# Two transformer-style layers: neighbourhood attention, delta rule, stick-breaking attention, retention, gated merge

A Trainium2 kernel in raw Bass, and a series of changes to it. Each change is traced through the code, then its result is given.

The kernel builds five instruction lists, the `Queue` objects `pe`, `act`, `dve`, `pool` and `sp`, and plays each on its engine at the end. A `put` can name (semaphore, count) tokens in `after`; the ACT, DVE and Pool lists also wait for their own previous counted instruction (each `Stream` keeps its own record of it) unless the put is marked free. Weight tiles arrive through `sp` in four `RAW` slots, ACT and DVE split them into high and low parts in eleven `WH` slots, and PE multiplies them with the staged activations. Head work runs as generators that `pump` steps between projection tiles by a modelled clock, using three `TM` buffers and regions of `WK` handed out by `Area.take`. Copies count 16 on a `Slot` semaphore, and readers wait for the full count.

## The inputs

The reference program's inputs, by name, type and shape:

~~~text
x: float32 [1, 1024, 1024]
norm_w: float32 [1, 1024]
w_in: float32 [1, 1024, 4112]
qk_gain_q: float32 [1, 64]
qk_gain_k: float32 [1, 64]
rpb: float32 [1, 8, 15, 31]
conv_w: float32 [1, 5, 1536]
a_log: float32 [1, 2, 4]
dt_bias: float32 [1, 2, 4]
dn_norm_w: float32 [1, 128]
w_out: float32 [1, 1024, 1024]
norm_gain_2: float32 [1, 1024]
w_in_2: float32 [1, 1024, 10240]
b_merge_2: float32 [1, 2, 1024]
sb_q_gain_2: float32 [1, 128]
sb_k_gain_2: float32 [1, 128]
ret_out_gain_2: float32 [1, 4, 256]
w_branch_sb_2: float32 [1, 1024, 1024]
w_branch_ret_2: float32 [1, 1024, 1024]
w_out_2: float32 [1, 1024, 1024]
~~~

## The kernel

This version passes the check below. Parts that the changes do not touch are left out, as marked.

~~~python
import numpy as np
import concourse.bass as bass
from concourse import mybir
from concourse.alu_op_type import AluOpType as ALU
from contextlib import ExitStack
F32 = mybir.dt.float32
F32R = mybir.dt.float32r
ACT = mybir.ActivationFunctionType
AX = mybir.AxisListType
EPS = 1e-6
NEG = -1.0e30
class Queue:
    def __init__(self, sem, chained, clock, tail):
        self.sem, self.chained = sem, chained
        self.clock, self.tail = clock, tail
        self.n = 0
        self.t = 0.0
        self.own = [0]
        self.seen = {}
        self.items = []
    def put(self, fn, after=(), sig=True, free=False, cost=100.0):
        waits = []
        start = max([self.t] + [self.clock.get((id(m), v), 0.0) for m, v in after])
        self.t = start + cost
        own = [(self.sem, self.own[0])] if self.chained and not free and self.own[0] else []
        for sem, v in [*after, *own]:
            if self.seen.get(id(sem), 0) < v:
                self.seen[id(sem)] = v
                waits.append((sem, v))
        self.items.append((waits, fn, sig))
        if sig:
            self.n += 1
            self.own[0] = self.n
            self.clock[(id(self.sem), self.n)] = self.t + self.tail
        if self.chained:
            self.clock["side"] = max(self.clock.get("side", 0.0), self.t + self.tail)
        return (self.sem, self.n)
    def last(self):
        return (self.sem, self.n)
    def play(self, eng):
        for waits, fn, sig in self.items:
            best = {}
            for sem, v in waits:
                if id(sem) not in best or best[id(sem)][1] < v:
                    best[id(sem)] = (sem, v)
            for sem, v in best.values():
                eng.wait_ge(sem, v)
            ins = fn(eng)
            if sig is True:
                ins.then_inc(self.sem, 1)
            elif sig:
                ins.then_inc(sig, 16)
class Slot:
    def __init__(self, sem):
        self.sem, self.n = sem, 0
    def token(self):
        return (self.sem, self.n)
def build(nc, x, norm_w, w_in, gq, gk, rpb, conv_w, a_log, dt_bias, dn_w, w_out,
          gain2, w_in2, b_merge, sbq, sbk, ret_gain, w_sb, w_ret, w_out2,
          masks, cossin, retmask, retcol, out):
    ctx = ExitStack()
    with ctx:
        def sb(name, shape, dt=F32):
            return ctx.enter_context(nc.sbuf_tensor(name, shape, dt))
        def semaphore(name):
            return ctx.enter_context(nc.semaphore(name))
        def scratch(name, shape):
            return nc.dram_tensor(name, shape, F32, kind="Internal").ap()
# ... lines 69 to 75 left out
        NSLOT = 11
        WH = sb("WH", [128, NSLOT, 1024], F32R)
        NRAW = 4
        RAW = sb("RAW", [128, NRAW, 512])
        TM = sb("TM", [128, 3, 4096])
        WKW = 11184
        WK = sb("WK", [128, WKW])
        PS = ctx.enter_context(nc.psum_tensor("PS", [128, 4096], F32))
        lent = ctx.enter_context(ExitStack())
        HH = lent.enter_context(nc.sbuf_tensor("HH", [128, 8, 1024], F32R))
        HL = lent.enter_context(nc.sbuf_tensor("HL", [128, 8, 1024], F32R))
        def bank(n, w=512, o=0):
            return PS[:, n * 512 + o:n * 512 + o + w]
        clock = {}
        pe = Queue(semaphore("s_pe"), False, clock, 200.0)
        act = Queue(semaphore("s_act"), True, clock, 100.0)
        dve = Queue(semaphore("s_dve"), True, clock, 100.0)
        pool = Queue(semaphore("s_pool"), True, clock, 100.0)
        sp = Queue(semaphore("s_sp"), False, clock, 0.0)
        def width(a):
            n = 1
            for d in a.shape[1:]:
                n *= d
            return n
        slots = []
        def slot(name):
            s = Slot(semaphore(name))
            slots.append(s)
            return s
        def mm(o, l, r, start, stop, after=(), sig=False):
            passes = 2.1 if l.dtype == F32 else 1
            return pe.put(lambda e: e.matmul(o, l, r, start=start, stop=stop), after, sig,
                          cost=passes * max(64, width(r)) / 2.4)
        def tr(o, i, after=(), sig=False):
            p = i.shape[0]
            b = i.base_partition() if callable(i.base_partition) else i.base_partition
            idn = ident[b:b + p, b:b + p] if p < 128 else ident
            return pe.put(lambda e: e.transpose(o, i, idn), after, sig, cost=60)
        def af(o, i, func, after=(), par=False, **kw):
            return act.put(lambda e: e.activation(o, i, func, **kw), after, free=par, cost=70 + 0.83 * width(o))
        def tt(q, o, a, b, op, after=()):
            c = 150 + 160 * width(o) if op == ALU.pow else 70 + (1.04 if q is dve else 2.4) * width(o)
            return q.put(lambda e: e.tensor_tensor(o, a, b, op), after, cost=c)
        def ts(q, o, a, s1, s2, op0, op1=None, after=(), par=False):
            c = 70 + (1.04 if q is dve else 5.0) * width(o)
            if op1 is None:
                return q.put(lambda e: e.tensor_scalar(o, a, s1, None, op0), after, free=par, cost=c)
            return q.put(lambda e: e.tensor_scalar(o, a, s1, s2, op0, op1), after, free=par, cost=c)
        def stt(o, a, s, b, op0, op1, after=()):
            return dve.put(lambda e: e.scalar_tensor_tensor(out=o, in0=a, scalar=s, in1=b, op0=op0, op1=op1), after,
                           cost=70 + 1.04 * width(o))
        def red(o, i, op, after=(), axis=AX.X):
            return dve.put(lambda e: e.tensor_reduce(o, i, axis, op), after, cost=70 + 1.04 * width(i))
        def recip(o, i, after=()):
            return dve.put(lambda e: e.reciprocal(o, i), after, cost=70 + 6.3 * width(o))
        def mset(q, o, v, after=()):
            return q.put(lambda e: e.memset(o, v), after)
        def dma(q, s, o, i, after=()):
            if q is sp:
                sp.put(lambda e: e.dma_start(o, i), after, s.sem)
                sp.n -= 1
            else:
                kept = q.own[0]
                q.put(lambda e: e.dma_start(o, i), after, s.sem)
                q.n -= 1
                q.own[0] = kept
            s.n += 16
            clock[(id(s.sem), s.n)] = q.t + 2000.0 + width(o) * 128 * 4 / 200.0
            return s.token()
        class Area:
            def __init__(self, at, end=WKW):
                self.at, self.end = at, end
            def take(self, n):
                a = self.at
                self.at += n
                assert self.at <= self.end, self.at
                return WK[:, a:a + n]
# ... lines 153 to 164 left out
        c_x = [slot(f"c_x{i}") for i in range(8)]
        def x_load(t):
            dma(sp, c_x[t], TM[:, 1 + t // 4, (t % 4) * 1024:(t % 4 + 1) * 1024], x[t * 128:(t + 1) * 128, :])
        c_const = slot("c_const")
        c_const2 = slot("c_const2")
        x_load(0)
        dma(sp, c_const, ident, masks[0])
        dma(sp, c_const, nw, norm_w)
        dma(pool, c_const2, nw2, gain2)
# ... lines 174 to 177 left out
        dma(pool, c_const2, sk_, sbk)
        t_const, t_const2 = c_const.token(), c_const2.token()
        mset(dve, one, 1.0)
        t_one = mset(dve, half, -0.5)
        def rsqrt(cols, n, after=()):
            a, r = ss[:, cols[0]:cols[1]], rs[:, cols[0]:cols[1]]
            ts(pool, a, a, 1.0 / n, EPS, ALU.mult, ALU.add, after=[*after, t_one])
            return tt(pool, r, a, half.to_broadcast([128, cols[1] - cols[0]]), ALU.pow)
        def seg(w, k):
            return w[k * 128:(k + 1) * 128, :]
# ... lines 188 to 190 left out
        def add_block(width, src, gain=None):
            blocks.append((width, src, gain))
        na_order = ["na0", "na1", "gates", "dn0", "na2", "dn1", "dn2", "na3", "dn3", "dz"]
        for b in na_order:
            n = int(b[-1]) if b[-1].isdigit() else 0
            if b == "gates":
                add_block(16, lambda k: w_in[k * 128:(k + 1) * 128, 4096:4112], nw)
            elif b == "dz":
                add_block(512, lambda k: w_segs[k * 128:(k + 1) * 128, 7, :], nw)
            elif b[:2] == "na":
                add_block(512, lambda k, p=n: w_segs[k * 128:(k + 1) * 128, 0:4, p * 128:(p + 1) * 128], nw)
            else:
                add_block(384, lambda k, h=n: w_segs[k * 128:(k + 1) * 128, 4:7, h * 128:(h + 1) * 128], nw)
        for cb in range(2):
            add_block(512, lambda k, cb=cb: w_out[k * 128:(k + 1) * 128, cb * 512:(cb + 1) * 512])
        sb_order = [0, 1, 2, (0, 0), 3, 4, (0, 1), 5, 6, 7]
        for h in sb_order:
            if isinstance(h, int):
                add_block(512, lambda k, h=h: w2_segs[k * 128:(k + 1) * 128, 0:4, h * 128:(h + 1) * 128], nw2)
            else:
                add_block(512, lambda k, g=h: w2_segs[k * 128:(k + 1) * 128, 8 + g[0], g[1] * 512:(g[1] + 1) * 512], nw2)
        ret_order = [(0, 4), (0, 6), (1, 4), "m0", (1, 6), (2, 4), (2, 6), (3, 4), (3, 6), "m1"]
        for b in ret_order:
            if isinstance(b, str):
                add_block(512, lambda k, c=512 * int(b[1]): w2_segs[k * 128:(k + 1) * 128, 9, c:c + 512], nw2)
            else:
                add_block(512, lambda k, h=b[0], s=b[1]: w2_segs[k * 128:(k + 1) * 128, s:s + 2, h * 256:(h + 1) * 256], nw2)
        for w in (w_sb, w_ret, w_out2):
            for cb in range(2):
                add_block(512, lambda k, w=w, cb=cb: w[k * 128:(k + 1) * 128, cb * 512:(cb + 1) * 512])
        tiles = [(b, k) for b in range(len(blocks)) for k in range(8)]
# ... lines 222 to 239 left out
        def prep_next():
            n = prepped[0]
            if n >= len(tiles):
                return
            b, k = tiles[n]
            width, _, gain = blocks[b]
            r, w = RAW[:, n % NRAW, 0:width], WH[:, n % NSLOT, :]
            arrived = (c_raw[n % NRAW].sem, 16 * (n // NRAW + 1))
            after = [arrived, t_const2 if gain is nw2 else t_const, *wh_free[n % NSLOT]]
            if gain is None:
                hi = af(w[:, 0:width], r, ACT.Copy, after=after, par=True)
                lo = tt(dve, w[:, 512:512 + width], r, w[:, 0:width].bitcast(F32), ALU.subtract, after=[hi])
            else:
                g = gain[:, k:k + 1]
                hi = af(w[:, 0:width], r, ACT.Copy, after=after, par=True, scale=g)
                lo = stt(w[:, 512:512 + width], r, g, w[:, 0:width].bitcast(F32), ALU.mult, ALU.subtract, after=[hi])
            ready[n] = lo
            raw_free[n % NRAW] = [lo]
            prepped[0] += 1
            load_next()
        for _ in range(NRAW):
            load_next()
        x_load(1)
        side = []
        class Stream:
            def __init__(self, gen):
                self.gen, self.wake = gen, 0.0
                self.own = [[q.n] for q in (act, dve, pool)]
# ... lines 268 to 288 left out
        def spawn(g):
            side.append(Stream(g))
        def pump(idle=False):
            ran = [s.step() for s in list(side)]
            if idle and not any(ran):
                later = [s.wake for s in side if s.wake > pe.t]
                assert later, "streams wait for each other"
                pe.t = min(later)
        def drain():
            while side:
                pump(True)
        def fence(but=()):
            marks = [q.last() for q in (pe, act, dve, pool)] + [
                s.token() for s in slots if s.n and s not in c_raw and s not in but]
            marks = [m for m in marks if m[1]]
            return marks
# ... lines 305 to 309 left out
        def next_bank():
            mb[0] += 1
            if ring_banks[mb[0] % len(ring_banks)] == open_bank[0]:
                mb[0] += 1
            return ring_banks[mb[0] % len(ring_banks)]
        def use_banks(banks, after=()):
            for b in banks:
                if b not in ring_banks:
                    mfree[b] = list(after)
            ring_banks[:] = banks
# ... lines 320 to 393 left out
        def staged(t):
            while t not in ht:
                pump(True)
            return [ht[t]]
# ... lines 398 to 400 left out
        use_banks(list(range(6)))
        def norm_in():
            for t in range(8):
                X = TM[:, 1 + t // 4, (t % 4) * 1024:(t % 4 + 1) * 1024]
                s = af(PS[:, 3072:4096], X, ACT.Square, after=[c_x[t].token()], accum_out=ss[:, 112 + t:113 + t])
                r = rsqrt((112 + t, 113 + t), 1024, after=[s])
                a = ts(dve, X, X, rs[:, 112 + t:113 + t], None, ALU.mult, after=[r])
                yield
                tm_free[1] = tm_free[2] = [to_stationary(t, X, [a])]
                yield "next"
        spawn(norm_in())
        for i_ in range(8):
            pe.t += 1000.0
            pump()
            prep_next()
            if i_ >= 3:
                x_load(i_ - 1)
        x_load(7)
        ts(dve, naq, naq, 0.125, None, ALU.mult, after=[t_const2])
        t_gain = ts(dve, sq_, sq_, 128.0 ** -0.5, None, ALU.mult)
        DNFIX = WKW - 512 - 1036
        area = Area(DNFIX, WKW - 512)
        tri = area.take(256).rearrange("p (d c) -> p d c", d=2)
        onesq = area.take(128)
        dnw = area.take(128)
        cw = area.take(60).rearrange("p (g j) -> p g j", j=5)
        cst = area.take(16)
        G, g_, beta, kdf, eGL, bg = (area.take(64) for _ in range(6))
        gtmp = area.take(64)
        c_dn = slot("c_dn")
        mset(dve, onesq, 1.0)
        t_dn = (c_dn.sem, 5 * 16)
        area = Area(base, WKW - 512)
        tab = [area.take(23 * 64).rearrange("p (j c) -> p j c", c=64) for _ in range(2)]
        qT = area.take(1024)
        kT = area.take(1024)
        S = [area.take(576) for _ in range(2)]
        PT = [area.take(640) for _ in range(2)]
        acc = area.take(2)
        nm = area.take(2)
        sums = area.take(2)
        rinv = area.take(2)
        sqt = area.take(256)
        stg = [area.take(512) for _ in range(3)]
        assert area.at <= DNFIX
        c_tab = [slot("c_tab0"), slot("c_tab1")]
        c_mix = [slot(f"c_mix{i}") for i in range(3)]
        w_start = []
        tab_free = [[], []]
        def load_table(h):
            T = tab[h % 2]
            tok = None
            for ro in range(2):
                src = rpb[h, 1 - ro:15 - ro, :, :].rearrange("j w c -> w j c")
                tok = dma(pool, c_tab[h % 2], T[ro * 64:(ro + 1) * 64, 0:14, :], src, after=tab_free[h % 2])
            F = T[:, 0:14, :]
            for ro in range(2):
                Fh = T[ro * 64:(ro + 1) * 64, 0:14, :]
                a = pool.put(lambda e, Fh=Fh: e.affine_select(
                    out=Fh[:, :, 0:48], in_=Fh[:, :, 0:48], pattern=[[0, 14], [1, 48]], compare_op=ALU.is_ge,
                    fill=NEG, base=8, channel_multiplier=-1), [tok])
                a = pool.put(lambda e, Fh=Fh: e.affine_select(
                    out=Fh[:, :, 16:64], in_=Fh[:, :, 16:64], pattern=[[0, 14], [-1, 48]], compare_op=ALU.is_ge,
                    fill=NEG, base=7 - 16, channel_multiplier=1))
            a = pool.put(lambda e: e.tensor_copy(T[:, 14:23, :], T[:, 2:11, :]))
            a = mset(pool, T[64:128, 14, :], NEG)
            a = mset(pool, T[0:64, 22, :], NEG)
            return a
        def transposed(dst, src, gain, after, bk, free):
            for g in range(2):
                for j in range(4):
                    tok = tr(bank(bk)[:, j * 128:(j + 1) * 128], src(g * 4 + j), after=[*after, *free], sig=(j == 3))
                if gain is None:
                    free = [af(dst[:, g * 512:(g + 1) * 512], bank(bk), ACT.Copy, after=[tok])]
                else:
                    free = [af(dst[:, g * 512:(g + 1) * 512], bank(bk), ACT.Copy, after=[tok, t_gain], scale=gain)]
                yield free
        def exp_ln_set():
            act.put(lambda e: e.preload_act_table_set("natural_log_exp_and_others"), sig=False, cost=1300)
        def silu_in_place(z, e, after=()):
            a = af(z, z, ACT.Silu, after=after)
            if e:
                exp_ln_set()
            return a
        state = {"pe_na": [[], []], "table": {}}
        done = {}
        def na_side(p, buf, ev):
            B = TM[:, buf, :].rearrange("p (t c) -> p t c", c=512)
            qk = B[:, :, 0:256].rearrange("p t (g d) -> p t g d", d=64)
            c0 = (p % 3) * 32
            r = rsqrt((c0, c0 + 32), 64, after=[ev])
            sc = rs[:, c0:c0 + 32].rearrange("p (t g) -> p t g", g=4)
            for t in range(8):
                a = tt(dve, qk[:, t], qk[:, t], sc[:, t].unsqueeze(2).to_broadcast([128, 4, 64]), ALU.mult, after=[r])
            yield
            while p and not (done.get(("na", p - 1, 0)) and done.get(("na", p - 1, 1))):
                yield "idle"
            free = [*state.get("pt_free0", []), *state["pe_na"][0], *state["pe_na"][1]]
            for dst, o, g in ((qT, 0, naq), (kT, 128, nak)):
                for f in transposed(dst, lambda t, o=o: B[:, t, o:o + 128], g, [a, *w_start], 4, free):
                    free = f
                    yield
            state["pt_free0"] = free
            sz = silu_in_place(B[:, :, 384:512], True, after=[pe.last()])
            state[("qk", p)] = [free[0], sz]
            done[("naqk", p)] = True
        def na_head(p, buf, h):
            B = TM[:, buf, :].rearrange("p (t c) -> p t c", c=512)
# ... lines 509 to 511 left out
            hd = 2 * p + h
            tok_tab = state["table"][hd]
            T = tab[h]
            P = slice(h * 64, h * 64 + 64)
# ... lines 516 to 520 left out
            for i in range(8):
# ... lines 522 to 552 left out
                V = B[:, :, 256 + h * 64:256 + h * 64 + 64]
                O = PS[:, c0 + 896:c0 + 960]
# ... lines 555 to 565 left out
            if hd + 2 < 8:
                state["table"][hd + 2] = load_table(hd + 2)
            state["pe_na"][h] = [pe.last(), o]
            done[("na", p, h)] = True
# ... lines 570 to 574 left out
        def na_consume(buf, p):
            B = TM[:, buf, :].rearrange("p (t c) -> p t c", c=512)
            def f(t, ps, tok):
                a = af(B[:, t, :], ps, ACT.Copy, after=[tok, *tm_free[buf]])
                q = B[:, t, 0:256]
                tt(dve, sqt, q, q, ALU.mult, after=[a, *w_start])
                c0 = (p % 3) * 32 + t * 4
                red(ss[:, c0:c0 + 4], sqt.rearrange("p (g d) -> p g d", d=64), ALU.add)
                return [a]
            return f
        c_stg = [slot(f"c_stg{i}") for i in range(3)]
        stg_free = [list(w_start) for _ in range(3)]
        n_stg = [0]
        spilled = {}
        def spill(ps, tok, dst, name):
            i = n_stg[0] % 3
            n_stg[0] += 1
            a = af(stg[i], ps, ACT.Copy, after=[tok, *stg_free[i]])
            w = dma(pool, c_stg[i], dst, stg[i], after=[a])
            stg_free[i] = [w]
            spilled.setdefault(name, []).append(w)
            return [a]
        def gates_side(tok):
            gv = gt_in.rearrange("p t (d k h) -> p d k h t", d=2, k=2)
            def col(a, d):
                return a[:, d * 32:(d + 1) * 32].rearrange("p (h t) -> p h t", t=8)
            for d in range(2):
                a = af(col(beta, d), gv[:, d, 0], ACT.Exp, scale=-1.0, after=[tok])
            al = af(cst[:, 0:8], cst[:, 0:8], ACT.Exp, after=[t_dn])
            yield
            ts(dve, beta, beta, 1.0, None, ALU.add, after=[a])
            recip(beta, beta)
            for d in range(2):
                db = cst[:, 8 + 4 * d:12 + 4 * d].unsqueeze(2).to_broadcast([128, 4, 8])
                a = tt(dve, col(g_, d), gv[:, d, 1], db, ALU.add, after=[t_dn, al, tok])
            yield
            a = af(gtmp, g_, ACT.Abs, after=[a])
# ... lines 612 to 615 left out
            for d in range(2):
                ab = cst[:, 4 * d:4 * d + 4].unsqueeze(2).to_broadcast([128, 4, 8])
                tt(dve, col(g_, d), col(g_, d), ab, ALU.mult)
            gg = ts(dve, g_, g_, -1.0, None, ALU.mult)
# ... lines 620 to 622 left out
            for d in range(2):
                mm(ps[:, 32 * d:32 * d + 32], tri[:, d, :], g_[:, 32 * d:32 * d + 32], True, True,
                   after=[gg, t_dn, *mfree[m]])
            tok = mm(ps[:, 64:128], onesq, g_, True, True, sig=True)
            a = af(G, ps[:, 0:64], ACT.Copy, after=[tok])
# ... lines 628 to 637 left out
        def gt_consume(t, ps, tok):
            return [af(gt_in[:, t, :], ps, ACT.Copy, after=[tok])]
        OB = [1, 0, 2, 1]
        c_r = [slot("c_r0"), slot("c_r1")]
        dn_st = {}
        def transposed_ring(dst, src, after):
            for g in range(2):
                m = next_bank()
                for j in range(4):
                    tok = tr(bank(m)[:, j * 128:(j + 1) * 128], src(g * 4 + j), after=[*after, *mfree[m]], sig=(j == 3))
                a = af(dst[:, g * 512:(g + 1) * 512], bank(m), ACT.Copy, after=[tok])
                mfree[m] = [a]
                yield a
        def load_raw(h, RB, after):
            R = RB.rearrange("p (g t) -> p g t", t=1028)
            mset(pool, R[:, :, 0:2], 0.0, after=after)
            pad = mset(pool, R[:, :, 1026:1028], 0.0)
            return [pad, dma(pool, c_r[h % 2], R[:, :, 2:1026], dnr_d[h], after=[*after, *spilled[("dn", h)]])]
        def dn_prepare(h, RB, raw, after):
            ob = OB[h]
            R = RB.rearrange("p (g t) -> p g t", t=1028)
            C = TM[:, ob, 0:3072].rearrange("p (g t) -> p g t", t=1024)
            yield raw[1]
            for c in range(3):
                w = cw[:, c * 4 + h, :]
                a = af(C[:, c, :], R[:, c, 0:1024], ACT.Copy, after=[*raw, t_dn, *after], scale=w[:, 0:1])
                for j in range(1, 5):
                    a = stt(C[:, c, :], R[:, c, j:j + 1024], w[:, j:j + 1], C[:, c, :], ALU.mult, ALU.add, after=[a])
                    yield
            s = silu_in_place(C, True, after=[a])
            yield
            qt = RB[:, 0:1024].rearrange("p (t c) -> p t c", c=128)
            kt0 = RB[:, 1024:2048].rearrange("p (t c) -> p t c", c=128)
            e = RB[:, 2048:3072].rearrange("p (t c) -> p t c", c=128)
            kt = TM[:, ob, 2048:3072].rearrange("p (t c) -> p t c", c=128)
            vt = TM[:, ob, 3072:4096].rearrange("p (t c) -> p t c", c=128)
            for c, dst in ((0, qt), (1, kt0), (2, vt)):
                for f in transposed_ring(dst.rearrange("p t c -> p (t c)"), lambda t, c=c: C[:, c, t * 128:(t + 1) * 128], [s]):
# ... lines 676 to 683 left out
            a = ts(dve, rs[:, 96:104], rs[:, 96:104], 128.0 ** -0.5, None, ALU.mult, after=[a])
            a = tt(dve, qt, qt, rs[:, 96:104].unsqueeze(2).to_broadcast([128, 8, 128]), ALU.mult)
            a = tt(dve, kt, kt0, rs[:, 104:112].unsqueeze(2).to_broadcast([128, 8, 128]), ALU.mult, after=[f])
            yield
            for c, src in ((0, qt), (1, kt)):
# ... lines 689 to 692 left out
        def prepare_first():
            while not done.get(("naw", 1)) or not done.get(("naw", 2)):
                yield "idle"
            RB = TM[:, 2, 0:3084]
            raw = load_raw(0, RB, tm_free[2])
            yield
            yield from dn_prepare(0, RB, raw, tm_free[1])
        def first_tile_hook(t):
            tok = staged(t)
            if 7 in ht and not state["table"]:
                state["table"][0] = load_table(0)
                state["table"][1] = load_table(1)
                dma(pool, c_dn, tri, masks[15:17].rearrange("m p c -> p m c"))
                dma(pool, c_dn, dnw, dn_w.to_broadcast([128, 128]))
                dma(pool, c_dn, cw, conv_w)
                dma(pool, c_dn, cst[:, 0:8], a_log.to_broadcast([128, 8]))
                dma(pool, c_dn, cst[:, 8:16], dt_bias.to_broadcast([128, 8]))
            return tok
        for b in na_order:
# ... lines 712 to 721 left out
            else:
# ... lines 723 to 726 left out
                if n == 0:
                    use_banks([0, 1])
                    for b_ in range(2, 8):
                        w_start.extend(mfree[b_])
                spawn(na_side(n, buf, dve.last()))
                spawn(na_head(n, buf, 0))
# ... lines 733 to 738 left out
        OA = area.take(1024).rearrange("p (t c) -> p t c", c=128)
# ... lines 740 to 743 left out
        H0 = lent.enter_context(nc.sbuf_tensor("H0", [128, 8192], F32))
        H1 = lent.enter_context(nc.sbuf_tensor("H1", [128, 8192], F32))
        RBS = [H0[:, 0:3084], H0[:, 3084:6168]]
        mk32 = H0[:, 6168:6168 + 14 * 128].rearrange("p (m c) -> p m c", c=128)
        sets.append([H1[:, i * 512:(i + 1) * 512] for i in range(7)])
        MK = H1[:, 3584:3584 + 14 * 64].bitcast(mybir.dt.bfloat16).rearrange("p (l d c) -> p l d c", l=7, d=2)
        c_mk = slot("c_mk")
        mset(dve, St, 0.0, after=mark)
        act.put(lambda e: e.activation(OA[:, 0, 0:1], St[:, 0, 0:1], ACT.Copy), [*mark, dve.last()])
        dma(pool, c_mk, mk32, masks[1:15].rearrange("m p c -> p m c"), after=mark)
        dn_mark = [dve.last(), act.last()]
        dn_st["raw"] = [None, load_raw(1, RBS[1], mark)]
        dn_st["raw"][0] = load_raw(2, RBS[0], mark)
        mkt = []
        def masks_in():
            yield c_mk.token()
            mkt.append(act.put(lambda e: e.activation(MK.rearrange("p l d c -> p (l d) c"), mk32, ACT.Copy),
                               [c_mk.token()], cost=1560))
        spawn(masks_in())
        dn_st["free7"] = []
        c_dz = slot("c_dz")
        out_free = {1: late_mark}
        def prepare_lane():
            for h in range(1, 4):
                raw = dn_st["raw"][h % 2]
                while h == 3 and not done.get(("dnall", 0)):
                    yield "idle"
                yield from dn_prepare(h, RBS[h % 2], raw, out_free[1] if h == 3 else late_mark)
                if h + 2 < 4:
                    dn_st["raw"][h % 2] = load_raw(h + 2, RBS[h % 2], [pe.last(), act.last(), dve.last()])
# ... lines 774 to 940 left out
        def lane(s):
            for n in range(s, 16, 3):
                yield from half_inverse(n // 4, OB[n // 4], n % 4, s)
        def rec_lane():
            for h in range(4):
                while h and not done.get(("dnall", h - 1)):
                    yield "idle"
                yield from recursion(h, OB[h])
# ... lines 949 to 954 left out
        HH = lent.enter_context(nc.sbuf_tensor("HH2", [128, 8, 1024], F32R))
        HL = lent.enter_context(nc.sbuf_tensor("HL2", [128, 8, 1024], F32R))
# ... lines 957 to 966 left out
        def feed(src):
            i = nring[0] % 4
            nring[0] += 1
            tok = dma(sp, c_ring[i], ring[i], src, after=ring_free[i])
            return ring[i], tok, i
# ... lines 972 to 982 left out
        def xt(t):
            return TM[:, t // 4, (t % 4) * 1024:(t % 4 + 1) * 1024]
# ... lines 985 to 994 left out
        def wo_consume(cb):
            def f(t, ps, tok):
                o = xt(t)[:, cb * 512:(cb + 1) * 512]
                a = tt(dve, o, ps, o, ALU.add, after=[tok, c_xr[t].token()])
                if cb:
                    todo.append((t, a, tok))
                return [a]
            return f
# ... lines 1003 to 1038 left out
        def norm_consume(buf, dh, ng, cols):
            B = TM[:, buf, :].rearrange("p (t c) -> p t c", c=512)
            def f(t, ps, tok):
                a = af(B[:, t, :], ps, ACT.Copy, after=[tok, *tm_free[buf]])
                q = B[:, t, 0:256]
                tt(dve, sqt, q, q, ALU.mult, after=[a, *w_start])
                red(ss[:, cols + t * ng:cols + t * ng + ng], sqt.rearrange("p (g d) -> p g d", d=dh), ALU.add)
                return [a]
            return f
        def sb_side(h, buf, ev):
            ln = h % 2
            W = lanes[ln]
# ... lines 1051 to 1053 left out
            B = TM[:, buf, :].rearrange("p (t c) -> p t c", c=512)
# ... lines 1055 to 1071 left out
            for i in range(8):
# ... lines 1073 to 1091 left out
                dve.put(lambda e, nk=nk: e.tensor_tensor_scan(
                    Pm[:, 1:nk][:, ::-1], one.to_broadcast([128, nk - 1]), Pm[:, 1:nk][:, ::-1], 0.0,
                    ALU.mult, ALU.add), cost=70 + 2.1 * nk)
                b = tt(dve, L[:, 0:nk - 1], L[:, 0:nk - 1], Pm[:, 1:nk], ALU.subtract)
# ... lines 1096 to 1109 left out
                O = bank(tb, 128)
# ... lines 1111 to 1128 left out
        def m_consume(g, cb, br):
            def f(t, ps, tok):
                i = n_s[0] % len(sbufs)
                n_s[0] += 1
                s = sbufs[i]
                a = tt(dve, s, ps, brow, ALU.add, after=[tok, br, *w_start, *sgf[i]])
                br_free[0] = [a]
                w = dma(pool, c_sg[i], sig_d[g, t * 128:(t + 1) * 128, cb * 512:(cb + 1) * 512], s, after=[a])
                sgf[i] = [w]
                return [a]
            return f
        def merge_gate(g, cb):
            br = dma(pool, c_br, brow, b_merge[g:g + 1, cb * 512:(cb + 1) * 512].to_broadcast([128, 512]),
                     after=br_free[0])
            token_groups(m_consume(g, cb, br), lambda t: [])
        for h in sb_order:
            if not isinstance(h, int):
                merge_gate(*h)
# ... lines 1147 to 1152 left out
        def plain_consume(buf):
            B = TM[:, buf, :].rearrange("p (t c) -> p t c", c=512)
            def f(t, ps, tok):
                return [af(B[:, t, :], ps, ACT.Copy, after=[tok, *tm_free[buf]])]
            return f
# ... lines 1158 to 1168 left out
        CS = area.take(2048).rearrange("p (s t c) -> p s t c", s=2, c=128)
        RQ = area.take(2048).rearrange("p (d t) -> p d t", d=2)
        RK = area.take(2048).rearrange("p (d t) -> p d t", d=2)
# ... lines 1172 to 1175 left out
        rc = area.take(8)
        grow = area.take(256)
        sbufs = [area.take(512) for _ in range(2)]
        c_rt = slot("c_rt")
        c_gr = slot("c_gr")
        c_ob = slot("c_ob")
        mset(dve, aTr, 0.0, after=mark)
        mset(pool, tq[2], 0.0, after=mark)
        act.put(lambda e: e.activation(Sr[0][:, 0, 0:1], aTr[:, 0:1], ACT.Copy), [*mark, dve.last()])
        dma(pool, c_rt, CS, cossin.rearrange("s (t p) c -> p s t c", p=128), after=mark)
        dma(pool, c_rt, rm, retmask.rearrange("h p c -> p h c"), after=mark)
        dma(pool, c_rt, rc, retcol, after=mark)
        w_start = [dve.last(), act.last(), pool.last(), c_rt.token()]
        tm_free = [list(mark) for _ in range(3)]
        state = {"b4": [], "b5": [], "b6": [], "qk": []}
        gam = [1.0 - 2.0 ** (-5.0 - h) for h in range(4)]
        def ret_side(h, bx, by, ev):
            BX = TM[:, bx, :].rearrange("p (t c) -> p t c", c=512)
            BY = TM[:, by, :].rearrange("p (t c) -> p t c", c=512)
            for t in range(8):
                v = BX[:, t, :].rearrange("p (g s c) -> p g s c", g=2, s=2)
                t1, t2 = v[:, :, 0, :], v[:, :, 1, :]
                c = CS[:, 0, t, :].unsqueeze(1).to_broadcast([128, 2, 128])
                s = CS[:, 1, t, :].unsqueeze(1).to_broadcast([128, 2, 128])
                tt(dve, tq[0], t1, c, ALU.mult, after=[*ev, *w_start])
                a = tt(dve, tq[1], t2, s, ALU.mult)
                b = tt(pool, tq[2], t1, s, ALU.mult, after=[*ev, *w_start])
                b = tt(pool, tq[3], t2, c, ALU.mult)
                tt(dve, t1, tq[0], tq[1], ALU.subtract, after=[b])
                b = tt(pool, t2, tq[2], tq[3], ALU.add, after=[a])
                yield
            rope = [b, dve.last()]
            while h and not done.get(("ret", h - 1)):
                yield "idle"
            gr = dma(pool, c_gr, grow, ret_gain[h:h + 1, :].to_broadcast([128, 256]), after=[*w_start, *state.get("grow", [])])
            free = state["b4"]
            for dst, o in ((RQ, 0), (RK, 256)):
                for dh in range(2):
                    for f in transposed(dst[:, dh, :], lambda t, o=o, dh=dh: BX[:, t, o + dh * 128:o + dh * 128 + 128],
                                        None, [*rope, *w_start, *state["qk"]], 4, free):
                        free = f
                        yield
# ... lines 1218 to 1224 left out
            yield
            s_tok = [mset(dve, Sr[0], 0.0, after=w_start)]
            for c in range(8):
                cc = slice(c * 128, (c + 1) * 128)
# ... lines 1229 to 1255 left out
            O = BX[:, :, 0:256]
# ... lines 1257 to 1260 left out
            yield
            tt(dve, O, O, rs[:, h % 2 * 8:h % 2 * 8 + 8].unsqueeze(2).to_broadcast([128, 8, 256]), ALU.mult, after=[r])
            a = tt(dve, O, O, grow.unsqueeze(1).to_broadcast([128, 8, 256]), ALU.mult, after=[gr])
            state["grow"] = [a]
            a = tt(dve, O, O, BY[:, :, 256:512], ALU.mult, after=[sz])
            w = dma(pool, c_ob, ob_d.rearrange("(t p) c -> p t c", p=128)[:, :, h * 256:(h + 1) * 256], O, after=[a])
# ... lines 1267 to 1300 left out
        def merged(t):
            return TM[:, t // 4, (t % 4) * 1024:(t % 4 + 1) * 1024]
        def feed_small(src):
            i = n_g[0] % 4
            n_g[0] += 1
            tok = dma(pool, c_st[i], sgt[i], src, after=sg_free[i])
            return sgt[i], tok, i
        fed = {}
        def restage(src, cb, leave=None):
            def hook(t):
                for n in ((0, 1) if t == 0 else (t + 1,)):
                    if n < 8:
                        fed[n] = feed_small(src[n * 128:(n + 1) * 128, cb * 512:(cb + 1) * 512])
                while t not in ht:
                    pump(True)
                now = [ht[t]]
                if leave is not None and t:
                    leave.append(t - 1)
                return now
            return hook
# ... lines 1321 to 1332 left out
        def swap_merged(left, new):
            for t in range(8):
                while t not in left:
                    yield "idle"
                yield mdone[t]
                new[t] = to_stationary(t, merged(t), [mdone[t]])
                yield
# ... lines 1340 to 1368 left out
        def final_consume(cb):
            def f(t, ps, tok):
                s, st, i = fed.pop(t)
                o = ot[n_o[0] % 4]
                j = n_o[0] % 4
                n_o[0] += 1
                a = tt(dve, o, ps, s, ALU.add, after=[tok, st, *ot_free[j]])
                sg_free[i] = [a]
                w = dma(pool, c_ot[j], out[t * 128:(t + 1) * 128, cb * 512:(cb + 1) * 512], o, after=[a])
                ot_free[j] = [w]
                return [a]
            return f
        n_o = [0]
        token_groups(final_consume(0), restage(x1_d, 0))
        token_groups(final_consume(1), restage(x1_d, 1))
        ends = [s.token() for s in slots]
        block = ctx.enter_context(nc.Block())
        @block.sync
        def _(eng):
            sp.play(eng)
            for sem, v in ends:
                eng.wait_ge(sem, v)
        @block.tensor
        def _(eng):
            pe.play(eng)
        @block.scalar
        def _(eng):
            act.play(eng)
        @block.vector
        def _(eng):
            dve.play(eng)
        @block.gpsimd
        def _(eng):
            pool.play(eng)
def constants():
    i = np.arange(128)
    eye = np.eye(128, dtype=np.float32)
    planes = [eye]
    for b in (2, 4, 8, 16, 32, 64):
        pair = (i[:, None] // (2 * b)) == (i[None, :] // (2 * b))
        low = pair & (i[:, None] // b % 2 == 1) & (i[None, :] // b % 2 == 0)
        planes += [low.T.astype(np.float32), low.astype(np.float32)]
    pair = (i[:, None] // 2) == (i[None, :] // 2)
    low = pair & (i[:, None] % 2 == 1) & (i[None, :] % 2 == 0)
    planes += [low.T.astype(np.float32), low.astype(np.float32)]
    planes += [(i[:, None] <= i[None, :]).astype(np.float32), (i[:, None] >= i[None, :]).astype(np.float32)]
    planes += [(i[:, None] > i[None, :]).astype(np.float32)]
    masks = np.stack(planes)
    inv = (10000.0 ** (-np.arange(0, 256, 2, dtype=np.float32) / np.float32(256))).astype(np.float32)
    ang = np.arange(1024, dtype=np.float32)[:, None] * inv[None, :]
    cs = np.stack([np.cos(ang), np.sin(ang)]).astype(np.float32)
    rm = np.zeros((4, 128, 128), np.float32)
    rc = np.zeros((128, 8), np.float32)
    for h in range(4):
        lg = np.log1p(-np.exp2(-5.0 - h))
        s, t = i[:, None], i[None, :]
        rm[h] = np.where(s // 64 <= t // 64, np.exp(lg * (np.abs(t - s) - (t + 1.0))), 0.0) / 16.0
        rc[:, h] = np.exp(lg * (i + 1.0))
        rc[:, 4 + h] = np.exp(lg * (127.0 - i)) / 16.0
    return masks, cs, rm, rc
def kernel(**inputs):
    import concourse.bacc as bacc
    from concourse.bass_utils import run_bass_kernel_spmd
    a = {k: np.asarray(v)[0] for k, v in inputs.items()}
    masks, cs, rm, rc = constants()
    pad = np.pad(a["rpb"], ((0, 0), (0, 0), (48, 48)))
    tabs = np.stack([pad[:, :, 63 - w:127 - w] for w in range(64)], axis=2)
    arrays = {
        "x": a["x"],
# ... lines 1438 to 1441 left out
        "rpb": tabs,
        "conv_w": a["conv_w"].reshape(5, 12, 128).transpose(2, 1, 0),
        "a_log": a["a_log"].reshape(1, 8),
        "dt_bias": a["dt_bias"].reshape(1, 8),
        "dn_w": a["dn_norm_w"][None, :],
        "w_out": a["w_out"],
        "gain2": a["norm_gain_2"].reshape(8, 128).T,
# ... lines 1449 to 1451 left out
        "sbk": a["sb_k_gain_2"][:, None],
        "ret_gain": a["ret_out_gain_2"],
        "w_sb": a["w_branch_sb_2"],
        "w_ret": a["w_branch_ret_2"],
        "w_out2": a["w_out_2"],
        "masks": masks, "cossin": cs, "retmask": rm, "retcol": rc,
    }
    nc = bacc.Bacc("TRN2", target_bir_lowering=False, num_devices=1)
    given, args = {}, []
    for name, v in arrays.items():
        v = np.ascontiguousarray(v)
        given[f"in_{name}"] = v
        args.append(nc.dram_tensor(f"in_{name}", v.shape, mybir.dt.from_np(v.dtype), kind="ExternalInput").ap())
    args.append(nc.dram_tensor("out_0", [1024, 1024], F32, kind="ExternalOutput").ap())
    build(nc, *args)
    r = run_bass_kernel_spmd(nc, [given], core_ids=[0])
    return np.asarray(r.results[0]["out_0"]).reshape(1, 1024, 1024)
~~~

## The check

Each version is built for the chip and then run in the instruction-level simulator with its race detector on. The run must end, and the outputs must be finite and agree with the reference within bounds. A version can fail by a data race (a PSUM bank conflict among them), a semaphore race, a deadlock, NaN or inf, wrong values, a read of memory that it has not written, or a refusal by the build. The simulator fills memory that was never written with NaN and refuses most reads of bytes that still belong to an earlier tile.

## Change 1, to the kernel above

~~~diff
--- before.py
+++ after.py
@@ -428,8 +428,13 @@
         G, g_, beta, kdf, eGL, bg = (area.take(64) for _ in range(6))
         gtmp = area.take(64)
         c_dn = slot("c_dn")
+        dma(pool, c_dn, tri, masks[15:17].rearrange("m p c -> p m c"))
+        dma(pool, c_dn, dnw, dn_w.to_broadcast([128, 128]))
+        dma(pool, c_dn, cw, conv_w)
+        dma(pool, c_dn, cst[:, 0:8], a_log.to_broadcast([128, 8]))
+        dma(pool, c_dn, cst[:, 8:16], dt_bias.to_broadcast([128, 8]))
         mset(dve, onesq, 1.0)
-        t_dn = (c_dn.sem, 5 * 16)
+        t_dn = c_dn.token()
         area = Area(base, WKW - 512)
         tab = [area.take(23 * 64).rearrange("p (j c) -> p j c", c=64) for _ in range(2)]
         qT = area.take(1024)
@@ -483,6 +488,8 @@
                 exp_ln_set()
             return a
         state = {"pe_na": [[], []], "table": {}}
+        state["table"][0] = load_table(0)
+        state["table"][1] = load_table(1)
         done = {}
         def na_side(p, buf, ev):
             B = TM[:, buf, :].rearrange("p (t c) -> p t c", c=512)
@@ -657,7 +664,6 @@
             ob = OB[h]
             R = RB.rearrange("p (g t) -> p g t", t=1028)
             C = TM[:, ob, 0:3072].rearrange("p (g t) -> p g t", t=1024)
-            yield raw[1]
             for c in range(3):
                 w = cw[:, c * 4 + h, :]
                 a = af(C[:, c, :], R[:, c, 0:1024], ACT.Copy, after=[*raw, t_dn, *after], scale=w[:, 0:1])
~~~

The change issues the `c_dn` loads and the first two `load_table` calls before the projections instead of from `first_tile_hook`, takes `t_dn` from `c_dn.token()`, and drops `yield raw[1]`. Two things are to be checked: whether the `WK` bytes of `tab` and the `c_dn` targets have no other user at that time, and whether `dn_prepare`'s first read of `R` still waits for the `load_raw` transfer.

`DNFIX` is 11184 - 512 - 1036 = 9636, and `tri`, `dnw`, `cw` and `cst` are takes above it. `tab` is two takes of 1472 columns from `base`, and `assert area.at <= DNFIX` keeps it and its neighbours below. Around the moved loads, the printed lines of `norm_in` and `prep_next` write `TM`, `PS[:, 3072:4096]`, `ss`, `rs` and `WH`; `to_stationary` is not printed, but in the kernel above the same loads name no token of it either. Five copies bring `c_dn` to 80, the count `5 * 16` named. `state["table"]` now has two entries, so `not state["table"]` is false in `first_tile_hook` and nothing is loaded twice. In `load_table` the first `affine_select` waits for `tok`, 32 on `c_tab`, and `na_head` takes the last Pool token. This place holds.

`raw` is `[pad, dma(pool, c_r[h % 2], ...)]`. `yield raw[1]` puts nothing on a queue. The first read of `R` is the ACT copy with `after=[*raw, t_dn, *after]`, so ACT itself waits for the transfer on `c_r[h % 2]`, for `pad`, and for `cw` through 80. Each `stt` on `R` has `after=[a]`, so DVE follows that copy. The transfer still precedes every read.

Verdict: it passes the check.

Result: the version passed the check.

## Change 2, to the kernel above

~~~diff
--- before.py
+++ after.py
@@ -1407,7 +1407,7 @@
     for b in (2, 4, 8, 16, 32, 64):
         pair = (i[:, None] // (2 * b)) == (i[None, :] // (2 * b))
         low = pair & (i[:, None] // b % 2 == 1) & (i[None, :] // b % 2 == 0)
-        planes += [low.T.astype(np.float32), low.astype(np.float32)]
+        planes += [low.astype(np.float32), low.T.astype(np.float32)]
     pair = (i[:, None] // 2) == (i[None, :] // 2)
     low = pair & (i[:, None] % 2 == 1) & (i[None, :] % 2 == 0)
     planes += [low.T.astype(np.float32), low.astype(np.float32)]
~~~

In `constants`, the change swaps the two planes of each pair for block sizes 2 to 64, so `low` precedes `low.T`, and leaves the last pair alone. Two things are to be checked: whether `MK[:, l, d]` holds, at each of these levels, the triangle that `half_inverse` needs for direction `d`, and whether those six pairs and the unchanged pair follow the orientation their readers expect.

In `masks`, plane 0 is `eye`, planes 1 to 12 are the pairs for sizes 2 to 64, 13 and 14 the pair for size 1, 15 and 16 the triangles. `masks[1:15]` goes through `mk32` into `MK`, so `l` 0 to 5 are sizes 2 to 64, `l` 6 is size 1, and `d` picks within a pair. `low` has an odd row block and an even column block: row above column in number, the lower triangle. The direction shows in `tri[:, d, :]`: `matmul` forms `tri.T @ g_`, and plane 15, `i <= j`, sums for direction 0 up to `j`, an upper plane. Direction 0 therefore goes with `low.T`. For size 2, `MK[:, 0, 0]` now has a one at row 2, column 0, where one at row 0, column 2 belongs.

The pair at `l` 6 and `tri` stay upper, then lower, and the diff leaves the reading lines alone. So each direction gets one triangle at six levels and the other at the seventh. `low` and `low.T` share no nonzero entry, so six levels mask away the blocks that the triangular inverse needs. Masks stay 0 or 1 and no wait changes: the run ends with finite, wrong values in `out`.

Verdict: it gives wrong values.

Result: the version gave wrong values.

~~~text
output 0 (1, 1024, 1024): relative error 3.624e-01 (under 2e-2 is asked for); farthest at (0, 265, 689): -140.99136352539062 for 161.74012756347656
~~~

## Change 3, on top of change 1

~~~diff
--- before.py
+++ after.py
@@ -413,9 +413,8 @@
             pe.t += 1000.0
             pump()
             prep_next()
-            if i_ >= 3:
-                x_load(i_ - 1)
-        x_load(7)
+            if i_ < 6:
+                x_load(2 + i_)
         ts(dve, naq, naq, 0.125, None, ALU.mult, after=[t_const2])
         t_gain = ts(dve, sq_, sq_, 128.0 ** -0.5, None, ALU.mult)
         DNFIX = WKW - 512 - 1036
~~~

The change issues `x_load(2)` to `x_load(7)` in the first six iterations of the `prep_next` loop instead of from the fourth iteration on and after it. Two things are to be checked: whether every `c_x[t].token()` is taken in `norm_in` after its `x_load(t)` is queued, and whether no `RAW` load ahead of an `x_load` on `sp` waits for work that needs that `x_load`.

`x_load(0)` and `x_load(1)` stand ahead of the loop, and iterations 0 to 5 end with `x_load(2 + i_)`, so tiles 2 to 7 are queued once each and `x_load(t)` closes iteration `t - 2`. `norm_in` yields twice per tile, and each iteration calls `pump()` once, ahead of its `x_load`. Even a pump that carried the stream through a whole tile would take `c_x[t].token()` no earlier than iteration `t - 1`, after its load. Each token is then 16, not 0, and `ACT.Square` waits for it. Each load has its own quarter of `TM[:, 1]` or `TM[:, 2]`.

`sp` issues in order. In iteration `i_`, `prep_next` puts `hi` on ACT and `lo` on DVE for tile `i_`, stores `[lo]` in `raw_free` and calls `load_next()`, ahead of `x_load(2 + i_)`. What stands before `hi` and `lo` was put no later than that iteration, and every `c_x` token among its waits belongs to a load already on `sp`, as the first place shows. Of the `x_load`s, a `RAW` load thus depends on those ahead of itself alone, and no circle forms.

Verdict: it passes the check.

Result: the version passed the check.
